# A change to a kernel

A Trainium2 kernel in raw Bass for eight cores. Each change is traced through the code before it is run; then its result is given, and at the end why.

## The inputs

From the reference program:

~~~python
D_MODEL = 1024
BATCH = 8
SEQ = 2048
DEPTH = 1
CHUNK = 64
SSD_HEADS = 16
SSD_HEAD_DIM = 64
SSD_INNER = SSD_HEADS * SSD_HEAD_DIM
SSD_GROUPS = 2
SSD_STATE = 128
SSD_CONV = 4
SSD_SCAN_CHUNK = CHUNK
CONV_DIM = SSD_INNER + 2 * SSD_GROUPS * SSD_STATE
SB_HEADS = 16
SB_HEAD_DIM = 64
SB_INNER = SB_HEADS * SB_HEAD_DIM
SB_BLOCK = 128
N_BRANCH = 2
IN_SIZES = (SSD_INNER, CONV_DIM, SSD_HEADS, SB_INNER, SB_INNER, SB_INNER, SB_INNER, N_BRANCH * D_MODEL)
IN_COLS = sum(IN_SIZES)
EPS = 1e-6
def setup_inputs(seed: int = 0) -> dict:
    key = jax.random.key(seed)
    ks = jax.random.split(key, 16)
    f32 = jnp.float32
    x = jax.random.normal(ks[0], (BATCH, SEQ, D_MODEL), f32)
    norm_pre = 1.0 + 0.05 * jax.random.normal(ks[1], (DEPTH, D_MODEL), f32)
    w_in = jax.random.normal(ks[2], (DEPTH, D_MODEL, IN_COLS), f32) * D_MODEL ** -0.5
    b_gate = 0.02 * jax.random.normal(ks[3], (DEPTH, N_BRANCH * D_MODEL), f32)
    conv_w = jax.random.normal(ks[4], (DEPTH, SSD_CONV, CONV_DIM), f32) * SSD_CONV ** -0.5
    conv_b = 0.02 * jax.random.normal(ks[5], (DEPTH, CONV_DIM), f32)
    u = jax.random.uniform(ks[6], (DEPTH, SSD_HEADS), f32)
    dt0 = jnp.exp(u * (math.log(0.1) - math.log(0.001)) + math.log(0.001))
    dt_bias = dt0 + jnp.log(-jnp.expm1(-dt0))
    a_log = jnp.log(jax.random.uniform(ks[7], (DEPTH, SSD_HEADS), f32, 1.0, 16.0))
    d_skip = 1.0 + 0.05 * jax.random.normal(ks[8], (DEPTH, SSD_HEADS), f32)
    ssd_norm = 1.0 + 0.05 * jax.random.normal(ks[9], (DEPTH, SSD_INNER), f32)
    w_ssd_proj = jax.random.normal(ks[10], (DEPTH, SSD_INNER, D_MODEL), f32) * SSD_INNER ** -0.5
    w_sb_proj = jax.random.normal(ks[11], (DEPTH, SB_INNER, D_MODEL), f32) * SB_INNER ** -0.5
    w_out = jax.random.normal(ks[12], (DEPTH, D_MODEL, D_MODEL), f32) * D_MODEL ** -0.5
    norm_post = 1.0 + 0.05 * jax.random.normal(ks[13], (DEPTH, D_MODEL), f32)
    return {"x": x, "norm_pre": norm_pre, "w_in": w_in, "b_gate": b_gate,
            "conv_w": conv_w, "conv_b": conv_b, "dt_bias": dt_bias, "a_log": a_log,
            "d_skip": d_skip, "ssd_norm": ssd_norm, "w_ssd_proj": w_ssd_proj,
            "w_sb_proj": w_sb_proj, "w_out": w_out, "norm_post": norm_post}
~~~

## The kernel

This version passes the check below. Parts that the changes do not touch are left out, as marked.

~~~python
import numpy as np
import concourse.bass as bass
import concourse.mybir as mybir
from concourse.bass_utils import run_bass_kernel_spmd
F32 = mybir.dt.float32
BF16 = mybir.dt.bfloat16
AF = mybir.ActivationFunctionType
ALU = mybir.AluOpType
L = 2048
D = 1024
NT = 16
EPS = 1e-6
NDMA = 24
C_ZSSD, C_XBC, C_DT, C_Q, C_K, C_V, C_ZSB, C_G = 0, 1024, 2560, 2576, 3600, 4624, 5648, 6672
class Op:
    __slots__ = ("eng", "idx", "signal", "semval")
    def __init__(self, eng, idx):
        self.eng = eng
# ... lines 19 to 21 left out
class Buf:
    __slots__ = ("wr", "rd", "excl")
    def __init__(self, excl=False):
        self.wr = None
        self.rd = {}
        self.excl = excl
class Sched:
    ENG = ["pe", "act", "dve", "pool", "sp"]
    def __init__(self, nc):
# ... lines 31 to 34 left out
        self.sem = {n: nc.alloc_semaphore("s_" + n) for n in ["pe", "act", "dve", "pool"]}
# ... lines 36 to 40 left out
    def _deps(self, eng, reads, writes, extra=()):
        deps = {}
        def add(o):
# ... lines 44 to 70 left out
    def op(self, eng, fn, r=(), w=()):
        waits = self._deps(eng, r, w)
        o = Op(eng, self.cnt[eng])
        self.cnt[eng] += 1
        self.prog[eng].append(("op", waits, fn, o))
        for b in r:
            b.rd[eng] = o
        for b in w:
            b.wr = o
            b.rd = {}
        return o
    def dma(self, q, out, in_, r=(), w=()):
        half = NDMA // 2
        if q == "pool":
            j = half + self.drr_sw % half
            self.drr_sw += 1
        else:
            j = self.drr % half
            self.drr += 1
        key = "dma%d" % j
        extra = [self.dlast[j]] if self.dlast[j] is not None else []
        waits = self._deps(q, r, w, extra)
        o = Op(key, self.dcnt[j])
        self.dcnt[j] += 1
        o.signal = True
        o.semval = 16 * (o.idx + 1)
        self.dlast[j] = o
        self.prog[q].append(("dma", waits, (out, in_, j), o))
        for b in r:
            b.rd[key] = o
        for b in w:
            b.wr = o
            b.rd = {}
        return o
    def wait_ops(self, eng, ops):
        waits = self._deps(eng, (), (), ops)
        self.prog[eng].append(("wait", waits, None, None))
    def fence(self):
        last = []
        for n in ["pe", "act", "dve", "pool"]:
            for kind, waits, fn, o in reversed(self.prog[n]):
                if kind == "op":
                    last.append(o)
                    break
        last += [o for o in self.dlast if o is not None]
        for n in self.ENG:
            self.wait_ops(n, last)
    def _semh(self, o):
        if o.eng.startswith("dma"):
            return self.dsem[int(o.eng[3:])]
        return self.sem[o.eng]
    def emit(self):
# ... lines 123 to 140 left out
        with nc.Block() as block:
            @block.tensor
            def _(e):
                run("pe", e)
            @block.scalar
            def _(e):
                run("act", e)
            @block.vector
            def _(e):
                run("dve", e)
            @block.gpsimd
            def _(e):
                run("pool", e)
            @block.sync
            def _(e):
                run("sp", e)
def make_consts():
    a = np.arange(128)
    ident = (a[:, None] == a[None, :]).astype(np.float32)
# ... lines 160 to 166 left out
NCONST = 7
(CI_ID, CI_LE, CI_GT, CI_ONES, CI_NEGGE, CI_NEGONES, CI_MASKM) = range(7)
def build(dbg=None, upto="all"):
    nc = bass.Bass("TRN2", target_bir_lowering=False)
    dbg = dbg or []
    def din(name, shape):
        return nc.dram_tensor(name, list(shape), F32, kind="ExternalInput").ap()
    x_d = din("x", [L, D])
# ... lines 175 to 178 left out
    cst_d = din("cst", [128, NCONST * 128])
    npre_d = din("npre_pc", [128, 8])
    npost_d = din("npost_bc", [128, D])
    ssdn_d = din("ssdn_bc", [128, D])
    bgate_d = din("bgate_pc", [128, 16])
    convw_d = din("convw_pc", [128, 48])
    convb_d = din("convb_pc", [128, 12])
    hv_d = din("headvec_bc", [128, 48])
    y_d = nc.dram_tensor("y", [L, D], F32, kind="ExternalOutput").ap()
    dbg_d = {}
    for name, shape in dbg:
        dbg_d[name] = nc.dram_tensor("dbg_" + name, list(shape), F32, kind="ExternalOutput").ap()
    K = Sched(nc)
    def sb(name, shape, dt=F32):
        return nc.alloc_sbuf_tensor(name, list(shape), dt)
    cf = sb("cf", [128, NCONST * 128], F32)
    cb = sb("cb", [128, NCONST * 128], BF16)
    B_cf, B_cb = Buf(), Buf()
    def CF(i):
        return cf[:, i * 128:(i + 1) * 128]
# ... lines 199 to 211 stand in the diff
    ps = [psall[:, i, :] for i in range(8)]
# ... lines 213 to 227 stand in the diff
    wrr = [0]
    w_in_v = w_in.rearrange("(c p) e -> p c e", p=128)
    def load_w(segs, src=None):
        i = wrr[0] % 2
        wrr[0] += 1
        srcv = w_in_v if src is None else src
        off = 0
        ops = []
        for si, (c0, n) in enumerate(segs):
            if si == 0:
                o = K.dma("pool", wst[i][:, :, off:off + n], srcv[:, :, c0:c0 + n], w=B_wst[i])
            else:
                o = K.dma("pool", wst[i][:, :, off:off + n], srcv[:, :, c0:c0 + n])
            ops.append(o)
            off += n
        for s in range(4):
# ... lines 244 to 300 stand in the diff
        nc.sbuf_base, nc.sbuf_top = m
    def finish(dumps):
        for it in dumps:
            if it is None:
                continue
            name, ap, bufs = it
            out_ops.append(K.dma("sp", dbg_d[name], ap, r=bufs))
        K.wait_ops("sp", out_ops)
        K.emit()
        return nc
    def dump_bf(name, src_ap, shape, bufs):
        dst = dbg_d[name]
        if len(shape) == 3:
# ... lines 314 to 323 stand in the diff
        for c in range(8):
            K.op("pe", lambda e, c=c: e.matmul(ps[bank][:], lhsT=wt[:, c, coff:coff + 128],
                                                rhs=hT[:, c, g * 512:(g + 1) * 512], start=(c == 0), stop=(c == 7)),
                 r=list(bw) + hT_bufs(g), w=[B_ps[bank]])
    def proj_tok(wt, bw, coff, ncols, t, out_ap, bank):
        for c in range(8):
# ... lines 330 to 335 stand in the diff
    Btok = sb("Btok", [128, NT, 256], BF16)
    B_Btok = [Buf() for _ in range(NT)]
    BT = sb("BT", [128, 2, L], BF16)
# ... lines 339 to 488 stand in the diff
    B_xw = [Buf(), Buf()]
    msc = sb("msc", [128, 256])
    B_msc = Buf()
    seg = [sb("seg%d" % i, [128, 16, 128]) for i in range(2)]
    B_seg = [[Buf(), Buf()] for _ in range(2)]
    def load_seg(c):
        K.dma("sp", seg[c % 2][:].rearrange("p h l -> p (h l)"),
              cs_dr[c * 16:(c + 1) * 16, :].rearrange("h l -> (h l)").unsqueeze(0).to_broadcast([128, 2048]),
              r=[B_csd], w=B_seg[c % 2])
    load_seg(0)
    attnT = sb("attnT", [128, 16, 128], BF16)
    B_attn = [Buf() for _ in range(16)]
# ... lines 501 to 505 left out
    B_gn = [Buf(), Buf()]
# ... lines 507 to 509 left out
    B_prevbf = [Buf(), Buf()]
    sst = sb("sst", [128, 8])
    B_sst = [Buf(), Buf()]
    B_sst2 = Buf()
    def front(c):
        tok = slice(c * 128, (c + 1) * 128)
        xw_, bxw = xw[c % 2], B_xw[c % 2]
# ... lines 517 to 522 stand in the diff
            r=bsg + [B_cs], w=bsg)
        K.op("dve", lambda e: e.tensor_scalar(out=sg[:], in0=sg[:], scalar1=60.0, scalar2=None, op0=ALU.min), r=bsg, w=bsg)
        yield
        for g in range(2):
            K.op("act", lambda e, g=g: e.activation(out=sg[:, g * 8:(g + 1) * 8, :], in_=sg[:, g * 8:(g + 1) * 8, :], func=AF.Exp),
                 r=[bsg[g]], w=[bsg[g]])
        for g in range(2):
            K.op("pe", lambda e, g=g: e.matmul(ps[2][:, g * 128:(g + 1) * 128], lhsT=BT[:, g, tok], rhs=CT[:, g, tok],
                                               start=True, stop=True),
                 r=[B_BT[g], B_CT[g]], w=[B_ps[2]])
        K.op("dve", lambda e: e.tensor_tensor(out=msc[:].rearrange("p (g l) -> p g l", g=2),
                                              in0=ps[2][:, 0:256].rearrange("p (g l) -> p g l", g=2),
                                              in1=CF(CI_LE).unsqueeze(1).to_broadcast([128, 2, 128]), op=ALU.mult),
             r=[B_ps[2], B_cf], w=[B_msc])
        yield
        K.op("dve", lambda e: e.tensor_tensor(
            out=xw_[:].rearrange("p (h d) -> p h d", h=16), in0=xs_tok[:, c, :].rearrange("p (h d) -> p h d", h=16),
            in1=dts[:, 6, c, :].unsqueeze(2).to_broadcast([128, 16, 64]), op=ALU.mult),
            r=[B_xs[c], B_dts], w=[bxw])
        yield
# ... lines 543 to 549 stand in the diff
                out=attnT[:, g * 8:(g + 1) * 8, :], in0=sg[:, g * 8:(g + 1) * 8, :],
                in1=msc[:, g * 128:(g + 1) * 128].unsqueeze(1).to_broadcast([128, 8, 128]), op=ALU.mult),
                r=[bsg[g], B_msc], w=B_attn[g * 8:(g + 1) * 8])
            yield
            for h in range(g * 8, g * 8 + 8):
                K.op("pe", lambda e, h=h, g=g: e.matmul(
                    ps[5 + g][:, (h % 8) * 64:(h % 8 + 1) * 64], lhsT=attnT[:, h, :], rhs=xs_tok[:, c, h * 64:(h + 1) * 64],
                    start=True, stop=True), r=[B_attn[h], B_xs[c]], w=[B_ps[5 + g]])
            yield
        for g in range(2):
            K.op("dve", lambda e, g=g: e.tensor_tensor(out=yA_[:, g * 512:(g + 1) * 512], in0=ps[5 + g][:],
                                                       in1=yA_[:, g * 512:(g + 1) * 512], op=ALU.add),
                 r=[B_ps[5 + g], byA[g]], w=[byA[g]])
            yield
    def back(c):
        tok = slice(c * 128, (c + 1) * 128)
        s_, bs_ = sz[c % 2], B_sz[c % 2]
        xw_, bxw = xw[c % 2], B_xw[c % 2]
        yA_, byA = yA[c % 2], B_yA[c % 2]
        if c > 0:
            for g in range(2):
# ... lines 571 to 573 left out
                K.op("dve", lambda e, g=g: e.tensor_tensor(
# ... lines 575 to 577 left out
                    r=[B_ps[7], B_exa], w=[B_yB[g]])
                yield
        if c < NT - 1:
            for g in range(2):
                bank = 1 if g == 0 else 7
                K.op("pe", lambda e, g=g, bank=bank: e.matmul(
                    ps[bank][:], lhsT=Btok[:, c, g * 128:(g + 1) * 128], rhs=xw_[:, g * 512:(g + 1) * 512], start=True, stop=True),
                    r=[B_Btok[c], bxw], w=[B_ps[bank]])
                pv = prev[:, g * 512:(g + 1) * 512]
                if c == 0:
                    K.op("dve", lambda e, pv=pv, bank=bank: e.tensor_copy(out=pv, in_=ps[bank][:]), r=[B_ps[bank]], w=[B_prev[g]])
                else:
                    K.op("dve", lambda e, pv=pv, g=g: e.tensor_tensor(
                        out=pv.rearrange("p (h d) -> p h d", h=8), in0=pv.rearrange("p (h d) -> p h d", h=8),
                        in1=exa[:, c, 32 + g * 8:32 + (g + 1) * 8].unsqueeze(2).to_broadcast([128, 8, 64]), op=ALU.mult),
                        r=[B_prev[g], B_exa], w=[B_prev[g]])
                    K.op("dve", lambda e, pv=pv, bank=bank: e.tensor_tensor(out=pv, in0=ps[bank][:], in1=pv, op=ALU.add),
                         r=[B_ps[bank], B_prev[g]], w=[B_prev[g]])
# ... lines 596 to 606 stand in the diff
                K.op("dve", lambda e, hs=hs: e.tensor_tensor(out=yA_[:, hs], in0=yA_[:, hs], in1=yB[:, hs], op=ALU.add),
                     r=[byA[g], B_yB[g]], w=[byA[g]])
                yield
        for g in range(2):
            hs = slice(g * 512, (g + 1) * 512)
            K.op("dve", lambda e, hs=hs: e.tensor_tensor(out=yA_[:, hs], in0=yA_[:, hs], in1=s_[:, hs], op=ALU.mult),
                 r=[byA[g], bs_[g]], w=[byA[g]])
            yield
        for g in range(2):
            K.op("act", lambda e, g=g: e.activation(out=yB[:, g * 512:(g + 1) * 512], in_=yA_[:, g * 512:(g + 1) * 512],
                                                    func=AF.Square, accum_out=sst[:, g:g + 1]),
                 r=[byA[g]], w=[B_yB[g], B_sst[g]])
        K.op("act", lambda e: e.activation(out=sst[:, 2:4], in_=sst[:, 0:2], func=AF.Ln, bias=EPS, scale=1.0 / 512),
             r=B_sst, w=[B_sst2])
        K.op("act", lambda e: e.activation(out=sst[:, 4:6], in_=sst[:, 2:4], func=AF.Exp, scale=-0.5), r=[B_sst2], w=[B_sst2])
        yield
        for g in range(2):
# ... lines 624 to 630 stand in the diff
                                                  identity=CB(CI_ID)), r=[B_gn[i // 4], B_cb], w=[B_ps[0]])
        K.op("act", lambda e: e.activation(out=xs_tok[:, c, :], in_=psbf(0), func=AF.Copy), r=[B_ps[0]], w=[B_xs[c]])
        yield
    def interleave(gens, weights):
        active = [[g, w] for g, w in zip(gens, weights)]
        while active:
            for it in list(active):
                for _ in range(it[1]):
# ... lines 639 to 644 left out
    for c in range(NT):
# ... lines 646 to 683 left out
    def inproj_qk(hp, wt, bw):
        par, j = hp % 2, hp % 2
        for g in range(4):
            for kind in range(2):
                proj_feat(wt, bw, kind * 256 + j * 128, g, 7)
                dst, bd = ((kT, B_k), (qT, B_q))[1 - kind]
# ... lines 690 to 697 left out
    def inproj_all():
        for qt in range(4):
            if qt == 0:
                wt, bw = pre_w["ip0a"]
                wt2, bw2 = pre_w["ip0b"]
            else:
                wt, bw = load_w([(C_Q + qt * 256, 256), (C_K + qt * 256, 256)])
# ... lines 705 to 713 left out
    def bg_step(cur):
        k_ = len(done)
# ... lines 716 to 726 left out
    for hp in range(8):
        for Qs in ((3, 0), (2, 1)):
            blocks = []
            fs = 0
            for u, Q in enumerate(Qs):
                nblk = 4 * Q + 4
                for idx in range(nblk):
                    c = nblk - 1 - idx
                    i = c - 4 * Q
                    T = dict(hp=hp, Q=Q, u=u, idx=idx, c=c, i=i, q0=max(i, 0) * 128, fs=None)
# ... lines 737 to 745 left out
    def prep(T):
        hp, q0, c, Q, idx = T["hp"], T["q0"], T["c"], T["Q"], T["idx"]
        par = hp % 2
        b0 = 2 * (T["n"] % 3)
# ... lines 750 to 752 left out
        for a_ in range(2):
# ... lines 754 to 795 left out
    def act(T):
        q0 = T["q0"]
        b0 = 2 * (T["n"] % 3)
        if T["ph"] == 0:
            dst, bd = slot_ap(T)
            fn = AF.Softplus
        else:
            dst, bd = wtb[T["n"] % 3][:, :, q0:512], B_wt[T["n"] % 3]
# ... lines 804 to 813 left out
        for a_ in range(2):
# ... lines 815 to 853 left out
    for hf in range(2):
# ... lines 855 to 859 left out
    for i2 in range(2):
        wt, bw = pre_w["zsb%d" % i2]
        for j in range(4):
            hp = i2 * 4 + j
            for g in range(4):
                k_ = (j * 4 + g) % 2
                bank = 4 * k_
# ... lines 867 to 874 left out
    B_gs = [Buf(), Buf()]
    tt = [sb("tt%d" % i, [128, 512]) for i in range(2)]
    B_tt = [Buf(), Buf()]
    for d in range(8):
        wt, bw = load_w([(C_G + d * 128, 128), (C_G + 1024 + d * 128, 128)])
        if d == 5:
            K.dma("pool", wA[:, :, 0:512], wout_v[:, :, 0:512], w=[B_wA[0]])
        for g in range(4):
            st = (d * 4 + g) % 2
            ba, bb_, bg1, bg2 = 4 * st, 4 * st + 1, 4 * st + 2, 4 * st + 3
            yb = B_xs[4 * g:4 * g + 4]
# ... lines 886 to 889 left out
            ogb = [B_og[hp][a][g] for hp in range(8) for a in range(2)]
            for c in range(8):
                K.op("pe", lambda e, c=c, bb_=bb_, d=d, g=g: e.matmul(
                    ps[bb_][:], lhsT=wB[:, c, d * 128:(d + 1) * 128], rhs=ogT[:, c, g * 512:(g + 1) * 512],
                    start=(c == 0), stop=(c == 7)), r=[B_wB[d // 4]] + ogb, w=[B_ps[bb_]])
            proj_feat(wt, bw, 0, g, bg1)
            proj_feat(wt, bw, 128, g, bg2)
# ... lines 897 to 903 stand in the diff
                                                            op=ALU.add), r=[B_tt[0], B_tt[1]], w=B_mg[4 * g:4 * g + 4])
# ... lines 905 to 910 stand in the diff
    B_fin = [Buf()]
    junk2 = sb("junk2", [128, 512], BF16)
    B_junk2 = Buf()
    st2 = sb("st2", [128, 4 * NT])
    B_st2 = [Buf() for _ in range(NT)]
    for t0_ in range(2):
        K.dma("sp", xb2[t0_][:], x_d[t0_ * 128:(t0_ + 1) * 128, :], w=[B_xb2[t0_]])
    def fin_mm(t):
        b0 = 2 * (t % 3)
        for hf in range(2):
            for c in range(8):
                K.op("pe", lambda e, c=c, hf=hf, bank=b0 + hf: e.matmul(
                    ps[bank][:], lhsT=mergedT[:, c, t * 128:(t + 1) * 128], rhs=wA[:, c, hf * 512:(hf + 1) * 512],
                    start=(c == 0), stop=(c == 7)), r=[B_wA[hf], B_mg[t]], w=[B_ps[b0 + hf]])
    def fin_stats(t):
        b0 = 2 * (t % 3)
        for hf in range(2):
            K.op("act", lambda e, hf=hf, bank=b0 + hf: e.activation(out=junk2[:], in_=ps[bank][:],
                                                                    func=AF.Square, accum_out=st2[:, 4 * t + hf:4 * t + hf + 1]),
                 r=[B_ps[b0 + hf]], w=[B_junk2, B_st2[t]])
        K.op("dve", lambda e: e.tensor_tensor(out=st2[:, 4 * t + 2:4 * t + 3], in0=st2[:, 4 * t:4 * t + 1],
                                              in1=st2[:, 4 * t + 1:4 * t + 2], op=ALU.add), r=[B_st2[t]], w=[B_st2[t]])
        K.op("act", lambda e: e.activation(out=st2[:, 4 * t + 3:4 * t + 4], in_=st2[:, 4 * t + 2:4 * t + 3], func=AF.Ln,
                                           bias=EPS, scale=1.0 / D), r=[B_st2[t]], w=[B_st2[t]])
        K.op("act", lambda e: e.activation(out=st2[:, 4 * t + 2:4 * t + 3], in_=st2[:, 4 * t + 3:4 * t + 4], func=AF.Exp,
                                           scale=-0.5), r=[B_st2[t]], w=[B_st2[t]])
    def fin_apply(t):
        xt, bx = xb2[t % 3], B_xb2[t % 3]
        if t + 2 < NT:
            K.dma("sp", xb2[(t + 2) % 3][:], x_d[(t + 2) * 128:(t + 3) * 128, :], w=[B_xb2[(t + 2) % 3]])
        f_, bf_ = fin[0], B_fin[0]
        b0 = 2 * (t % 3)
        for hf in range(2):
# ... lines 944 to 950 stand in the diff
    fin_mm(1)
    fin_stats(0)
    for t in range(NT):
        if t + 2 < NT:
            fin_mm(t + 2)
        if t + 1 < NT:
            fin_stats(t + 1)
        fin_apply(t)
    K.wait_ops("sp", out_ops)
# ... lines 960 to 991 left out
~~~

## The check

Each version is built for the chip and then run in the instruction-level simulator with its race detector on. The run must end, and the outputs must be finite and agree with the reference within bounds. A version can fail by a data race, a semaphore race, a deadlock, NaN or inf, wrong values, a read of memory that it has not written, or a refusal by the build. The simulator fills memory that was never written with NaN and refuses most reads of bytes that still belong to an earlier tile.

## Change 1, to the kernel above

~~~diff
--- before.py
+++ after.py
@@ -199,13 +199,11 @@
     def CB(i):
         return cb[:, i * 128:(i + 1) * 128]
     npre = sb("npre", [128, 8])
-    npost = sb("npost", [128, D])
-    ssdn = sb("ssdn", [128, D])
     bgate = sb("bgate", [128, 16])
     convw = sb("convw", [128, 48])
     convb = sb("convb", [128, 12])
     hv = sb("hv", [128, 48])
-    B_par = Buf()
+    B_npre, B_bgate, B_convw, B_convb, B_hv, B_npost, B_ssdn = [Buf() for _ in range(7)]
     hT = sb("hT", [128, 8, L], BF16)
     B_hT = [Buf() for _ in range(NT)]
     psall = nc.alloc_psum_tensor("ps", [128, 8, 512], F32)
@@ -213,15 +211,6 @@
     B_ps = [Buf(excl=True) for _ in range(8)]
     def psbf(i):
         return ps[i].bitcast(BF16)
-    def load_consts():
-        K.dma("pool", cb[:], cst_d, w=[B_cb])
-        K.dma("sp", cf[:], cst_d, w=[B_cf])
-        ops_ = []
-        for t_, d_ in [(npre, npre_d), (npost, npost_d), (ssdn, ssdn_d), (bgate, bgate_d),
-                       (convw, convw_d), (convb, convb_d), (hv, hv_d)]:
-            ops_.append(K.dma("sp", t_[:], d_))
-        B_par.wr = ops_[-1]
-        return ops_
     out_ops = []
     wst = [sb("wst%d" % i, [128, 8, 512], BF16) for i in range(2)]
     B_wst = [[Buf() for _ in range(4)] for _ in range(2)]
@@ -244,57 +233,6 @@
             B_wst[i][s].wr = ops[s] if s < len(ops) else ops[0]
         return wst[i], B_wst[i]
     pre_w = {}
-    mA = (nc.sbuf_base, nc.sbuf_top)
-    xbuf = [sb("xbuf%d" % i, [128, D]) for i in range(4)]
-    B_xbuf = [Buf(), Buf(), Buf(), Buf()]
-    hb = [sb("hb%d" % i, [128, D], BF16) for i in range(2)]
-    B_hb = [Buf(), Buf()]
-    junk = sb("junk", [128, D], BF16)
-    B_junk = Buf()
-    stat = sb("stat", [128, 3 * NT])
-    B_stat = [Buf() for _ in range(NT)]
-    def a_stats(t):
-        xt, bx = xbuf[t % 4], B_xbuf[t % 4]
-        K.dma("sp", xt[:], x_d[t * 128:(t + 1) * 128, :], w=[bx])
-        ss = stat[:, 3 * t:3 * t + 1]
-        rms = stat[:, 3 * t + 1:3 * t + 2]
-        rstd = stat[:, 3 * t + 2:3 * t + 3]
-        K.op("dve", lambda e: e.scalar_tensor_tensor(out=junk[:], in0=xt[:], scalar=1.0, in1=xt[:], op0=ALU.mult, op1=ALU.mult,
-                                                     accum_out=ss), r=[bx], w=[B_junk, B_stat[t]])
-        K.op("act", lambda e: e.activation(out=rms, in_=ss, func=AF.Sqrt, bias=EPS, scale=1.0 / D),
-             r=[B_stat[t]], w=[B_stat[t]])
-        K.op("dve", lambda e: e.reciprocal(out=rstd, in_=rms), r=[B_stat[t]], w=[B_stat[t]])
-    def a_apply(t):
-        xt, bx = xbuf[t % 4], B_xbuf[t % 4]
-        rstd = stat[:, 3 * t + 2:3 * t + 3]
-        h_, bh = hb[t % 2], B_hb[t % 2]
-        K.op("act", lambda e: e.activation(out=h_[:], in_=xt[:], func=AF.Copy, scale=rstd), r=[bx, B_stat[t]], w=[bh])
-        pi = t % 2
-        for c in range(8):
-            K.op("pe", lambda e, c=c: e.transpose(out=psbf(pi)[:, c * 128:(c + 1) * 128],
-                                                  in_=h_[:, c * 128:(c + 1) * 128], identity=CB(CI_ID)),
-                 r=[bh, B_cb], w=[B_ps[pi]])
-    def a_evac(t):
-        pi = t % 2
-        K.op("dve", lambda e: e.tensor_tensor(
-            out=hT[:, :, t * 128:(t + 1) * 128],
-            in0=psbf(pi).rearrange("p (c l) -> p c l", c=8),
-            in1=npre[:, :].unsqueeze(2).to_broadcast([128, 8, 128]), op=ALU.mult),
-            r=[B_ps[pi], B_par], w=[B_hT[t]])
-    a_stats(0)
-    a_stats(1)
-    par_ops = load_consts()
-    pre_w["c1"] = load_w([(C_XBC, 512)])
-    K.wait_ops("dve", par_ops)
-    K.wait_ops("act", par_ops)
-    K.wait_ops("pe", par_ops)
-    for t in range(-1, NT):
-        if 0 <= t + 2 < NT:
-            a_stats(t + 2)
-        if 0 <= t + 1 < NT:
-            a_apply(t + 1)
-        if t >= 0:
-            a_evac(t)
     def mark():
         return (nc.sbuf_base, nc.sbuf_top)
     def release(m):
@@ -314,10 +252,6 @@
             dst = dst.rearrange("p (a b) -> p a b", a=shape[1])
         out_ops.append(K.dma("pool", dst, src_ap, r=bufs))
         return None
-    if upto == "A":
-        return finish([dump_bf("hT", hT[:], [128, 8, L], B_hT)])
-    K.fence()
-    release(mA)
     def hT_bufs(g):
         return B_hT[4 * g:4 * g + 4]
     def proj_feat(wt, bw, coff, g, bank):
@@ -330,6 +264,11 @@
             K.op("pe", lambda e, c=c: e.matmul(out_ap, lhsT=hT[:, c, t * 128:(t + 1) * 128],
                                                 rhs=wt[:, c, coff:coff + ncols], start=(c == 0), stop=(c == 7)),
                  r=list(bw) + [B_hT[t]], w=[B_ps[bank]])
+    def copy_op(eng, out_ap, in_ap, r, w):
+        if eng == "act":
+            K.op("act", lambda e: e.activation(out=out_ap, in_=in_ap, func=AF.Copy), r=r, w=w)
+        else:
+            K.op(eng, lambda e: e.tensor_copy(out=out_ap, in_=in_ap), r=r, w=w)
     xs_tok = sb("xs_tok", [128, NT, 1024], BF16)
     B_xs = [Buf() for _ in range(NT)]
     mC = mark()
@@ -339,150 +278,257 @@
     B_BT = [Buf(), Buf()]
     CT = sb("CT", [128, 2, L], BF16)
     B_CT = [Buf(), Buf()]
+    region = sb("region", [128, 4 * D])
+    dts = region[:, 0:1792].rearrange("p (k t h) -> p k t h", k=7, t=NT)
+    B_dts = Buf()
+    exa = region[:, 1792:2560].rearrange("p (t k) -> p t k", t=NT)
+    B_exa = Buf()
+    csT = region[:, 2560:2816].rearrange("p (k l) -> p k l", k=2)
+    B_csT = Buf()
+    aneg = region[:, 2816:2832]
+    B_aneg = Buf()
+    B_cs = Buf()
+    cs_dr = nc.dram_tensor("cs_rows", [256, 128], F32).ap()
+    B_csd = Buf()
+    sz_dr = nc.dram_tensor("sz_rows", [L, 1024], BF16).ap()
+    B_szd = [Buf() for _ in range(NT)]
+    mC1 = mark()
+    xbuf = [region[:, i * D:(i + 1) * D] for i in range(4)]
+    B_xbuf = [Buf(), Buf(), Buf(), Buf()]
+    hb = [sb("hb%d" % i, [128, D], BF16) for i in range(2)]
+    B_hb = [Buf(), Buf()]
+    junk = sb("junk", [128, D], BF16)
+    B_junk = Buf()
+    stat = sb("stat", [128, 2 * NT])
+    B_stat = [Buf() for _ in range(NT)]
     wz = sb("wz", [128, 8, 1040], BF16)
     B_wz = [Buf(), Buf(), Buf()]
-    K.dma("pool", wz[:, :, 1024:1040], w_in_v[:, :, C_DT:C_DT + 16], w=[B_wz[2]])
-    K.dma("pool", wz[:, :, 0:512], w_in_v[:, :, 0:512], w=[B_wz[0]])
-    K.dma("pool", wz[:, :, 512:1024], w_in_v[:, :, 512:1024], w=[B_wz[1]])
-    mC1 = mark()
     xraw = [sb("xraw%d" % i, [128, 3 + L]) for i in range(3)]
     B_xraw = [[Buf() for _ in range(5)] for _ in range(3)]
     acc = [sb("acc%d" % i, [128, L]) for i in range(2)]
     B_acc = [Buf(), Buf()]
     xcT = [sb("xcT%d" % i, [128, L], BF16) for i in range(2)]
     B_xcT = [Buf(), Buf()]
-    for i in range(3):
-        K.op("pool", lambda e, i=i: e.memset(xraw[i][:, 0:3], 0.0), w=[B_xraw[i][4]])
-    evq = [0]
-    def evac_eng():
-        evq[0] += 1
-        return "act" if evq[0] % 2 == 0 else "dve"
-    def copy_op(eng, out_ap, in_ap, r, w):
-        if eng == "act":
-            K.op("act", lambda e: e.activation(out=out_ap, in_=in_ap, func=AF.Copy), r=r, w=w)
-        else:
-            K.op(eng, lambda e: e.tensor_copy(out=out_ap, in_=in_ap), r=r, w=w)
-    c1w = {}
-    def projC(cbk):
-        if cbk == 0:
-            c1w["wt"], c1w["bw"] = pre_w["c1"]
-        elif cbk % 4 == 0:
-            c1w["wt"], c1w["bw"] = load_w([(C_XBC + (cbk // 4) * 512, 512)])
-        wt, bw = c1w["wt"], c1w["bw"]
-        j = cbk % 4
+    zst = [sb("zst%d" % i, [128, 1024], BF16) for i in range(2)]
+    B_zst = [[Buf(), Buf()] for _ in range(2)]
+    def a_load(t):
+        K.dma("sp", xbuf[t % 4], x_d[t * 128:(t + 1) * 128, :], w=[B_xbuf[t % 4]])
+    def a_stats(t):
+        xt, bx = xbuf[t % 4], B_xbuf[t % 4]
+        ss = stat[:, 2 * t:2 * t + 1]
+        rstd = stat[:, 2 * t + 1:2 * t + 2]
+        K.op("act", lambda e: e.activation(out=junk[:], in_=xt, func=AF.Square, scale=1.0 / 32.0, accum_out=ss),
+             r=[bx], w=[B_junk, B_stat[t]])
+        K.op("pool", lambda e: e.tensor_scalar(out=rstd, in0=ss, scalar1=EPS, scalar2=-0.5, op0=ALU.add, op1=ALU.pow),
+             r=[B_stat[t]], w=[B_stat[t]])
+    def a_apply(t):
+        xt, bx = xbuf[t % 4], B_xbuf[t % 4]
+        rstd = stat[:, 2 * t + 1:2 * t + 2]
+        h_, bh = hb[t % 2], B_hb[t % 2]
+        K.op("act", lambda e: e.activation(out=h_[:], in_=xt, func=AF.Copy, scale=rstd), r=[bx, B_stat[t]], w=[bh])
+        pi = t % 2
+        for c in range(8):
+            K.op("pe", lambda e, c=c: e.transpose(out=psbf(pi)[:, c * 128:(c + 1) * 128],
+                                                  in_=h_[:, c * 128:(c + 1) * 128], identity=CB(CI_ID)),
+                 r=[bh, B_cb], w=[B_ps[pi]])
+    def a_evac(t):
+        pi = t % 2
+        K.op("dve", lambda e: e.tensor_tensor(
+            out=hT[:, :, t * 128:(t + 1) * 128],
+            in0=psbf(pi).rearrange("p (c l) -> p c l", c=8),
+            in1=npre[:, :].unsqueeze(2).to_broadcast([128, 8, 128]), op=ALU.mult),
+            r=[B_ps[pi], B_npre], w=[B_hT[t]])
+    xw_blk = {}
+    def proj_g(cbk, g, eng):
+        wt, bw = xw_blk[cbk // 4]
         xi = cbk % 3
-        xr = xraw[xi]
-        for g in range(4):
-            bank = 2 + (cbk * 4 + g) % 4
-            proj_feat(wt, bw, j * 128, g, bank)
-            copy_op("act", xr[:, 3 + g * 512:3 + (g + 1) * 512], ps[bank][:], [B_ps[bank]], [B_xraw[xi][g]])
-    def convC(cbk):
-        xi = cbk % 3
-        ai = cbk % 2
-        xr = xraw[xi]
-        a_ = acc[ai]
+        bank = 2 + (cbk * 4 + g) % 4
+        proj_feat(wt, bw, (cbk % 4) * 128, g, bank)
+        copy_op(eng, xraw[xi][:, 3 + g * 512:3 + (g + 1) * 512], ps[bank][:], [B_ps[bank]], [B_xraw[xi][g]])
+    def z_unit(u):
+        t, hf = u // 2, u % 2
+        bank = 6 + hf
+        proj_tok(wz, [B_wz[hf]], hf * 512, 512, t, ps[bank][:], bank)
+        zs, bz = zst[t % 2], B_zst[t % 2]
+        K.op("act", lambda e: e.activation(out=zs[:, hf * 512:(hf + 1) * 512], in_=ps[bank][:], func=AF.Silu),
+             r=[B_ps[bank]], w=[bz[hf]])
+        if hf == 1:
+            K.dma("sp", sz_dr[t * 128:(t + 1) * 128, :], zs[:], r=bz, w=[B_szd[t]])
+    def ident(cbk):
+        xr, a_ = xraw[cbk % 3], acc[cbk % 2]
         K.op("act", lambda e: e.activation(
             out=a_[:], in_=xr[:, 3:3 + L], func=AF.Identity,
             scale=convw[:, cbk * 4 + 3:cbk * 4 + 4], bias=convb[:, cbk:cbk + 1]),
-            r=B_xraw[xi] + [B_par], w=[B_acc[ai]])
+            r=B_xraw[cbk % 3] + [B_convw, B_convb], w=[B_acc[cbk % 2]])
+    def taps(cbk):
+        xr, a_ = xraw[cbk % 3], acc[cbk % 2]
         for tap in (2, 1, 0):
             K.op("dve", lambda e, tap=tap: e.scalar_tensor_tensor(
                 out=a_[:], in0=xr[:, tap:tap + L], scalar=convw[:, cbk * 4 + tap:cbk * 4 + tap + 1],
                 in1=a_[:], op0=ALU.mult, op1=ALU.add),
-                r=B_xraw[xi] + [B_par, B_acc[ai]], w=[B_acc[ai]])
-        if cbk + 2 < 12:
-            projC(cbk + 2)
+                r=B_xraw[cbk % 3] + [B_convw, B_acc[cbk % 2]], w=[B_acc[cbk % 2]])
+    def conv_dst(cbk):
         if cbk < 8:
-            dst, bd = xcT[ai][:], B_xcT[ai]
-        elif cbk < 10:
-            dst, bd = BT[:, cbk - 8, :], B_BT[cbk - 8]
-        else:
-            dst, bd = CT[:, cbk - 10, :], B_CT[cbk - 10]
-        K.op("act", lambda e: e.activation(out=dst, in_=a_[:], func=AF.Silu), r=[B_acc[ai]], w=[bd])
+            return xcT[cbk % 2][:], B_xcT[cbk % 2]
         if cbk < 10:
-            for half in range(2):
-                pi = half
-                for i in range(8):
-                    t = half * 8 + i
-                    K.op("pe", lambda e, pi=pi, i=i, t=t: e.transpose(
-                        out=psbf(pi)[:, i * 128:(i + 1) * 128], in_=dst[:, t * 128:(t + 1) * 128],
-                        identity=CB(CI_ID)), r=[bd, B_cb], w=[B_ps[pi]])
-                if cbk < 8:
-                    oap = xs_tok[:, half * 8:(half + 1) * 8, cbk * 128:(cbk + 1) * 128]
-                    wb_ = B_xs[half * 8:(half + 1) * 8]
-                else:
-                    oap = Btok[:, half * 8:(half + 1) * 8, (cbk - 8) * 128:(cbk - 7) * 128]
-                    wb_ = B_Btok[half * 8:(half + 1) * 8]
-                copy_op("dve" if half == 0 else "act", oap, psbf(pi).rearrange("p (t l) -> p t l", t=8), [B_ps[pi]], wb_)
-    projC(0)
-    projC(1)
-    for cbk in range(12):
-        convC(cbk)
+            return BT[:, cbk - 8, :], B_BT[cbk - 8]
+        return CT[:, cbk - 10, :], B_CT[cbk - 10]
+    def silu(cbk):
+        dst, bd = conv_dst(cbk)
+        K.op("act", lambda e: e.activation(out=dst, in_=acc[cbk % 2][:], func=AF.Silu), r=[B_acc[cbk % 2]], w=[bd])
+    def trans(cbk):
+        if cbk >= 10:
+            return
+        src, bs = conv_dst(cbk)
+        for half in range(2):
+            for i in range(8):
+                t = half * 8 + i
+                K.op("pe", lambda e, half=half, i=i, t=t: e.transpose(
+                    out=psbf(half)[:, i * 128:(i + 1) * 128], in_=src[:, t * 128:(t + 1) * 128],
+                    identity=CB(CI_ID)), r=[bs, B_cb], w=[B_ps[half]])
+    def trans_evac(cbk):
+        if cbk >= 10:
+            return
+        for half in range(2):
+            ts_ = slice(half * 8, (half + 1) * 8)
+            if cbk < 8:
+                oap, wb_ = xs_tok[:, ts_, cbk * 128:(cbk + 1) * 128], B_xs[ts_]
+            else:
+                oap, wb_ = Btok[:, ts_, (cbk - 8) * 128:(cbk - 7) * 128], B_Btok[ts_]
+            copy_op("dve", oap, psbf(half).rearrange("p (t l) -> p t l", t=8), [B_ps[half]], wb_)
+    def dt_proj():
+        for t in range(NT):
+            proj_tok(wz, [B_wz[2]], 1024, 16, t, ps[6][:, t * 16:(t + 1) * 16], 6)
+        K.op("dve", lambda e: e.tensor_tensor(out=dts[:, 0, :, :], in0=ps[6][:, 0:NT * 16].rearrange("p (t h) -> p t h", t=NT),
+                                              in1=hv[:, 0:16].unsqueeze(1).to_broadcast([128, NT, 16]), op=ALU.add),
+             r=[B_ps[6], B_hv], w=[B_dts] + B_xbuf)
+        K.op("dve", lambda e: e.tensor_scalar(out=dts[:, 2, :, :], in0=dts[:, 0, :, :], scalar1=-1.0, scalar2=None, op0=ALU.mult),
+             r=[B_dts], w=[B_dts])
+        K.op("dve", lambda e: e.tensor_tensor(out=dts[:, 1, :, :], in0=dts[:, 0, :, :], in1=dts[:, 2, :, :], op=ALU.min),
+             r=[B_dts], w=[B_dts])
+    def dt_soft():
+        K.op("act", lambda e: e.activation(out=aneg, in_=hv[:, 16:32], func=AF.Exp), r=[B_hv], w=[B_aneg] + B_xbuf)
+        K.op("act", lambda e: e.activation(out=dts[:, 2, :, :], in_=dts[:, 1, :, :], func=AF.Exp, scale=1.0),
+             r=[B_dts], w=[B_dts])
+        K.op("act", lambda e: e.activation(out=dts[:, 3, :, :], in_=dts[:, 2, :, :], func=AF.Ln, bias=1.0, scale=1.0),
+             r=[B_dts], w=[B_dts])
+        K.op("dve", lambda e: e.tensor_scalar(out=aneg, in0=aneg, scalar1=-1.0, scalar2=None, op0=ALU.mult),
+             r=[B_aneg], w=[B_aneg])
+        K.op("dve", lambda e: e.scalar_tensor_tensor(out=dts[:, 4, :, :].rearrange("p t h -> p (t h)"),
+                                                     in0=dts[:, 0, :, :].rearrange("p t h -> p (t h)"), scalar=0.0,
+                                                     in1=dts[:, 3, :, :].rearrange("p t h -> p (t h)"),
+                                                     op0=ALU.max, op1=ALU.add), r=[B_dts], w=[B_dts])
+        K.op("dve", lambda e: e.tensor_tensor(out=dts[:, 5, :, :], in0=dts[:, 4, :, :],
+                                              in1=aneg.unsqueeze(1).to_broadcast([128, NT, 16]), op=ALU.mult),
+             r=[B_dts, B_aneg], w=[B_dts])
+        K.op("dve", lambda e: e.tensor_scalar(out=dts[:, 2, :, :], in0=dts[:, 4, :, :], scalar1=1e-18, scalar2=None, op0=ALU.max),
+             r=[B_dts], w=[B_dts])
+    def dt_cum():
+        for t in range(NT):
+            bank = 6 + t // 8
+            for k_, ci in enumerate((CI_LE, CI_GT, CI_ONES)):
+                col = (t % 8) * 48 + k_ * 16
+                K.op("pe", lambda e, bank=bank, col=col, ci=ci, t=t: e.matmul(
+                    ps[bank][:, col:col + 16], lhsT=CF(ci), rhs=dts[:, 5, t, :], start=True, stop=True),
+                    r=[B_cf, B_dts], w=[B_ps[bank]])
+        K.op("act", lambda e: e.activation(out=dts[:, 1, :, :], in_=dts[:, 2, :, :], func=AF.Ln), r=[B_dts], w=[B_cs, B_dts])
+        for hb_ in range(2):
+            K.op("act", lambda e, hb_=hb_: e.activation(
+                out=exa[:, hb_ * 8:(hb_ + 1) * 8, :].rearrange("p t k -> p (t k)"), in_=ps[6 + hb_][:, 0:384], func=AF.Exp),
+                r=[B_ps[6 + hb_]], w=[B_exa] + B_xbuf)
+        for hb_ in range(2):
+            K.op("dve", lambda e, hb_=hb_: e.tensor_copy(
+                out=dts[:, 0, hb_ * 8:(hb_ + 1) * 8, :],
+                in_=ps[6 + hb_][:, 0:384].rearrange("p (t k) -> p t k", t=8)[:, :, 0:16]), r=[B_ps[6 + hb_]], w=[B_cs, B_dts])
+    def dt_rows():
+        K.op("dve", lambda e: e.tensor_tensor(out=dts[:, 2, :, :], in0=dts[:, 0, :, :], in1=dts[:, 1, :, :], op=ALU.subtract),
+             r=[B_cs, B_dts], w=[B_cs, B_dts])
+        K.op("dve", lambda e: e.tensor_tensor(out=dts[:, 6, :, :], in0=dts[:, 4, :, :], in1=exa[:, :, 16:32], op=ALU.mult),
+             r=[B_dts, B_exa], w=[B_dts])
+        for k_ in range(2):
+            K.op("pe", lambda e, k_=k_: e.transpose(
+                out=ps[6][:, k_ * 128:(k_ + 1) * 128], in_=dts[:, 0, k_ * 8:(k_ + 1) * 8, :].rearrange("p t h -> p (t h)"),
+                identity=CF(CI_ID)), r=[B_cs, B_cf], w=[B_ps[6]])
+        K.op("dve", lambda e: e.tensor_copy(out=csT, in_=ps[6][:, 0:256].rearrange("p (k l) -> p k l", k=2)),
+             r=[B_ps[6]], w=[B_csT] + B_xbuf)
+        K.dma("sp", cs_dr.rearrange("(k p) l -> p k l", k=2), csT, r=[B_csT], w=[B_csd])
+    a_load(0)
+    K.dma("pool", cb[:], cst_d, w=[B_cb])
+    K.dma("sp", npre[:], npre_d, w=[B_npre])
+    a_load(1)
+    a_load(2)
+    a_load(3)
+    K.dma("sp", convw[:], convw_d, w=[B_convw])
+    K.dma("sp", convb[:], convb_d, w=[B_convb])
+    xw_blk[0] = load_w([(C_XBC, 512)])
+    for i in range(3):
+        K.op("pool", lambda e, i=i: e.memset(xraw[i][:, 0:3], 0.0), w=[B_xraw[i][4]])
+    a_stats(0)
+    a_stats(1)
+    for t in range(-1, NT):
+        if 0 <= t + 2 < NT and t >= 0:
+            a_stats(t + 2)
+        if 0 <= t + 1 < NT:
+            a_apply(t + 1)
+            if t + 5 < NT:
+                a_load(t + 5)
+        if t >= 0:
+            a_evac(t)
+        if t == 6:
+            xw_blk[1] = load_w([(C_XBC + 512, 512)])
+        if t == 11:
+            K.dma("pool", wz[:, :, 1024:1040], w_in_v[:, :, C_DT:C_DT + 16], r=[B_hT[10]], w=[B_wz[2]])
+            for hf in range(2):
+                K.dma("pool", wz[:, :, hf * 512:(hf + 1) * 512], w_in_v[:, :, hf * 512:(hf + 1) * 512], w=[B_wz[hf]])
+        if t >= 4 and t % 4 < 3:
+            proj_g(t % 4, t // 4 - 1, "dve" if t % 4 == 1 else "act")
+    K.dma("sp", hv[:], hv_d, w=[B_hv])
+    K.dma("sp", cf[:], cst_d, w=[B_cf])
+    K.dma("sp", bgate[:], bgate_d, w=[B_bgate])
+    for cbk in range(3):
+        proj_g(cbk, 3, "act")
+    if upto == "A":
+        return finish([dump_bf("hT", hT[:], [128, 8, L], B_hT)])
+    zq = list(range(32))
+    def z_units(n):
+        for _ in range(n):
+            if zq:
+                z_unit(zq.pop(0))
+    ident(0)
+    for i in range(12):
+        taps(i)
+        if i + 1 < 12:
+            ident(i + 1)
+        nb = i + 2
+        if 3 <= nb < 12:
+            proj_g(nb, 0, "act")
+            proj_g(nb, 1, "act")
+            if nb == 4:
+                xw_blk[2] = load_w([(C_XBC + 1024, 512)])
+        if i >= 1:
+            trans(i - 1)
+            trans_evac(i - 1)
+        if 3 <= nb < 12:
+            z_units(1)
+            proj_g(nb, 2, "act")
+            proj_g(nb, 3, "act")
+            z_units(1)
+        if i == 1:
+            dt_proj()
+        elif i == 2:
+            dt_soft()
+        elif i == 3:
+            dt_cum()
+        elif i == 4:
+            dt_rows()
+        if i == 0 or i >= 10:
+            z_units(4 if i == 0 else 5)
+        silu(i)
+    trans(11)
     K.fence()
     release(mC1)
-    dts = sb("dts", [128, 7, NT, 16])
-    B_dts = Buf()
-    exa = sb("exa", [128, NT, 48])
-    B_exa = Buf()
-    aneg = sb("aneg", [128, 16])
-    B_aneg = Buf()
-    K.op("act", lambda e: e.activation(out=aneg[:], in_=hv[:, 16:32], func=AF.Exp), r=[B_par], w=[B_aneg])
-    K.op("dve", lambda e: e.tensor_scalar(out=aneg[:], in0=aneg[:], scalar1=-1.0, scalar2=None, op0=ALU.mult),
-         r=[B_aneg], w=[B_aneg])
-    for t in range(NT):
-        proj_tok(wz, [B_wz[2]], 1024, 16, t, ps[2][:, t * 16:(t + 1) * 16], 2)
-    K.op("dve", lambda e: e.tensor_tensor(out=dts[:, 0, :, :], in0=ps[2][:, 0:NT * 16].rearrange("p (t h) -> p t h", t=NT),
-                                          in1=hv[:, 0:16].unsqueeze(1).to_broadcast([128, NT, 16]), op=ALU.add),
-         r=[B_ps[2], B_par], w=[B_dts])
-    K.op("dve", lambda e: e.tensor_scalar(out=dts[:, 2, :, :], in0=dts[:, 0, :, :], scalar1=-1.0, scalar2=None, op0=ALU.mult),
-         r=[B_dts], w=[B_dts])
-    K.op("dve", lambda e: e.tensor_tensor(out=dts[:, 1, :, :], in0=dts[:, 0, :, :], in1=dts[:, 2, :, :], op=ALU.min),
-         r=[B_dts], w=[B_dts])
-    K.op("act", lambda e: e.activation(out=dts[:, 2, :, :], in_=dts[:, 1, :, :], func=AF.Exp, scale=1.0),
-         r=[B_dts], w=[B_dts])
-    K.op("act", lambda e: e.activation(out=dts[:, 3, :, :], in_=dts[:, 2, :, :], func=AF.Ln, bias=1.0, scale=1.0),
-         r=[B_dts], w=[B_dts])
-    K.op("dve", lambda e: e.scalar_tensor_tensor(out=dts[:, 4, :, :].rearrange("p t h -> p (t h)"),
-                                                 in0=dts[:, 0, :, :].rearrange("p t h -> p (t h)"), scalar=0.0,
-                                                 in1=dts[:, 3, :, :].rearrange("p t h -> p (t h)"),
-                                                 op0=ALU.max, op1=ALU.add), r=[B_dts], w=[B_dts])
-    K.op("dve", lambda e: e.tensor_tensor(out=dts[:, 5, :, :], in0=dts[:, 4, :, :],
-                                          in1=aneg[:, :].unsqueeze(1).to_broadcast([128, NT, 16]), op=ALU.mult),
-         r=[B_dts, B_aneg], w=[B_dts])
-    for t in range(NT):
-        bank = 3 + t // 8
-        for k_, ci in enumerate((CI_LE, CI_GT, CI_ONES)):
-            col = (t % 8) * 48 + k_ * 16
-            K.op("pe", lambda e, bank=bank, col=col, ci=ci, t=t: e.matmul(
-                ps[bank][:, col:col + 16], lhsT=CF(ci), rhs=dts[:, 5, t, :], start=True, stop=True),
-                r=[B_cf, B_dts], w=[B_ps[bank]])
-    for hb_ in range(2):
-        K.op("act", lambda e, hb_=hb_: e.activation(
-            out=exa[:, hb_ * 8:(hb_ + 1) * 8, :].rearrange("p t k -> p (t k)"), in_=ps[3 + hb_][:, 0:384], func=AF.Exp),
-            r=[B_ps[3 + hb_]], w=[B_exa])
-    K.op("dve", lambda e: e.tensor_tensor(out=dts[:, 6, :, :], in0=dts[:, 4, :, :], in1=exa[:, :, 16:32], op=ALU.mult),
-         r=[B_dts, B_exa], w=[B_dts])
-    B_cs = Buf()
-    for hb_ in range(2):
-        K.op("dve", lambda e, hb_=hb_: e.tensor_copy(
-            out=dts[:, 0, hb_ * 8:(hb_ + 1) * 8, :],
-            in_=ps[3 + hb_][:, 0:384].rearrange("p (t k) -> p t k", t=8)[:, :, 0:16]), r=[B_ps[3 + hb_], B_dts], w=[B_cs])
-    csT = sb("csT", [128, 2, 128])
-    B_csT = Buf()
-    for k_ in range(2):
-        K.op("pe", lambda e, k_=k_: e.transpose(
-            out=ps[5][:, k_ * 128:(k_ + 1) * 128], in_=dts[:, 0, k_ * 8:(k_ + 1) * 8, :].rearrange("p t h -> p (t h)"),
-            identity=CF(CI_ID)), r=[B_cs, B_cf], w=[B_ps[5]])
-    K.op("dve", lambda e: e.tensor_copy(out=csT[:], in_=ps[5][:, 0:256].rearrange("p (k l) -> p k l", k=2)),
-         r=[B_ps[5]], w=[B_csT])
-    cs_dr = nc.dram_tensor("cs_rows", [256, 128], F32).ap()
-    B_csd = Buf()
-    K.dma("sp", cs_dr.rearrange("(k p) l -> p k l", k=2), csT[:], r=[B_csT], w=[B_csd])
-    K.op("dve", lambda e: e.tensor_scalar(out=dts[:, 2, :, :], in0=dts[:, 4, :, :], scalar1=1e-18, scalar2=None, op0=ALU.max),
-         r=[B_dts], w=[B_cs])
-    K.op("act", lambda e: e.activation(out=dts[:, 1, :, :], in_=dts[:, 2, :, :], func=AF.Ln), r=[B_cs], w=[B_cs])
-    K.op("dve", lambda e: e.tensor_tensor(out=dts[:, 2, :, :], in0=dts[:, 0, :, :], in1=dts[:, 1, :, :], op=ALU.subtract),
-         r=[B_cs], w=[B_cs])
+    ssdn = sb("ssdn", [128, D])
+    K.dma("sp", ssdn[:], ssdn_d, w=[B_ssdn])
     sz = [sb("sz%d" % i, [128, 1024], BF16) for i in range(2)]
     B_sz = [[Buf(), Buf()], [Buf(), Buf()]]
     xw = [sb("xw%d" % i, [128, 1024], BF16) for i in range(2)]
@@ -517,6 +563,7 @@
         yA_, byA = yA[c % 2], B_yA[c % 2]
         if c + 1 < NT:
             load_seg(c + 1)
+        K.dma("sp", sz[c % 2][:], sz_dr[c * 128:(c + 1) * 128, :], r=[B_szd[c]], w=B_sz[c % 2])
         sg, bsg = seg[c % 2], B_seg[c % 2]
         K.op("dve", lambda e: e.tensor_tensor(
             out=sg[:], in0=sg[:], in1=dts[:, 2, c, :].unsqueeze(2).to_broadcast([128, 16, 128]), op=ALU.subtract),
@@ -543,7 +590,7 @@
         K.op("dve", lambda e: e.tensor_tensor(
             out=yA_[:].rearrange("p (h d) -> p h d", h=16), in0=xs_tok[:, c, :].rearrange("p (h d) -> p h d", h=16),
             in1=hv[:, 32:48].unsqueeze(2).to_broadcast([128, 16, 64]), op=ALU.mult),
-            r=[B_xs[c], B_par], w=byA)
+            r=[B_xs[c], B_hv], w=byA)
         yield
         for g in range(2):
             K.op("dve", lambda e, g=g: e.tensor_tensor(
@@ -596,11 +643,6 @@
                 K.op("act", lambda e, pv=pv, g=g: e.activation(out=prevbf[:, g * 512:(g + 1) * 512], in_=pv, func=AF.Copy),
                      r=[B_prev[g]], w=[B_prevbf[g]])
                 yield
-        for hf in range(2):
-            proj_tok(wz, [B_wz[hf]], hf * 512, 512, c, ps[hf][:], hf)
-            K.op("act", lambda e, hf=hf: e.activation(out=s_[:, hf * 512:(hf + 1) * 512], in_=ps[hf][:], func=AF.Silu),
-                 r=[B_ps[hf]], w=[bs_[hf]])
-        yield
         if c > 0:
             for g in range(2):
                 hs = slice(g * 512, (g + 1) * 512)
@@ -624,7 +666,7 @@
             K.op("dve", lambda e, g=g: e.scalar_tensor_tensor(
                 out=gn[:, g * 512:(g + 1) * 512], in0=yA_[:, g * 512:(g + 1) * 512], scalar=sst[:, 4 + g:5 + g],
                 in1=ssdn[:, g * 512:(g + 1) * 512], op0=ALU.mult, op1=ALU.mult),
-                r=[byA[g], B_sst2, B_par], w=[B_gn[g]])
+                r=[byA[g], B_sst2, B_ssdn], w=[B_gn[g]])
             yield
         for i in range(8):
             K.op("pe", lambda e, i=i: e.transpose(out=psbf(0)[:, i * 128:(i + 1) * 128], in_=gn[:, i * 128:(i + 1) * 128],
@@ -897,7 +939,7 @@
             for k_, (bg, bo) in enumerate(((bg1, ba), (bg2, bb_))):
                 K.op("act", lambda e, k_=k_, bg=bg, d=d: e.activation(
                     out=gs[k_][:], in_=ps[bg][:], func=AF.Sigmoid, bias=bgate[:, k_ * 8 + d:k_ * 8 + d + 1], scale=1.0),
-                    r=[B_ps[bg], B_par], w=[B_gs[k_]])
+                    r=[B_ps[bg], B_bgate], w=[B_gs[k_]])
                 K.op("dve", lambda e, k_=k_, bo=bo: e.tensor_tensor(out=tt[k_][:], in0=ps[bo][:], in1=gs[k_][:], op=ALU.mult),
                      r=[B_ps[bo], B_gs[k_]], w=[B_tt[k_]])
             K.op("dve", lambda e, d=d, g=g: e.tensor_tensor(out=mergedT[:, d, g * 512:(g + 1) * 512], in0=tt[0][:], in1=tt[1][:],
@@ -905,6 +947,8 @@
     K.dma("pool", wA[:, :, 512:1024], wout_v[:, :, 512:1024], w=[B_wA[1]])
     K.fence()
     release(mF1)
+    npost = sb("npost", [128, D])
+    K.dma("sp", npost[:], npost_d, w=[B_npost])
     xb2 = [sb("xb2_%d" % i, [128, D]) for i in range(3)]
     B_xb2 = [Buf(), Buf(), Buf()]
     fin = [sb("fin0", [128, D])]
@@ -944,7 +988,7 @@
             K.op("dve", lambda e, hf=hf, bank=b0 + hf: e.scalar_tensor_tensor(
                 out=f_[:, hf * 512:(hf + 1) * 512], in0=ps[bank][:], scalar=st2[:, 4 * t + 2:4 * t + 3],
                 in1=npost[:, hf * 512:(hf + 1) * 512],
-                op0=ALU.mult, op1=ALU.mult), r=[B_ps[b0 + hf], B_st2[t], B_par], w=[bf_])
+                op0=ALU.mult, op1=ALU.mult), r=[B_ps[b0 + hf], B_st2[t], B_npost], w=[bf_])
         K.op("dve", lambda e: e.tensor_tensor(out=xt[:], in0=f_[:], in1=xt[:], op=ALU.add), r=[bf_, bx], w=[bx])
         out_ops.append(K.dma("sp", y_d[t * 128:(t + 1) * 128, :], xt[:], r=[bx]))
     fin_mm(0)
~~~

### Trace

1. The hunks in order.
   - Constants: `npost` and `ssdn` leave the persistent area. `B_par` splits into seven Bufs. `load_consts` goes.
   - Phase A's `xbuf`, `hb`, `junk`, `stat` and its loop go, with three `wait_ops`, one `K.fence()` and `release(mA)`.
   - `copy_op` moves up.
   - `region` [128, 4096] F32 now holds `dts`, `exa`, `csT`, `aneg` and the four `xbuf` views. `sz_dr` in DRAM and `zst` are new.
   - Phases A and C1, the z projection and the dt chain are woven together over banks 0-1, 2-5 and 6-7.
   - `ssdn` is allocated after `release(mC1)`. `front` loads `sz` from DRAM, and `back` loses its projection.
   - `npost` is allocated after `release(mF1)`. The remaining edits rename read Bufs.

2. Space in the merged phases A and C1, in bytes per partition.
   - Small tensors: cf 3584, cb 1792, npre 32, bgate 64, convw 192, convb 48, hv 192, which make 5904.
   - hT 32768, wst 16384 and xs_tok 32768 bring it to 87824. Btok, BT and CT (24576) make 112400, and region 16384 makes 128784.
   - hb 4096, junk 2048, stat 128 and wz 16640 make 151696. xraw 3 × 8204 = 24612 makes 176308.
   - acc 16384, xcT 8192 and zst 4096 make 204980.
   - The Trainium skill's SBUF page gives about 208 KiB usable. That leaves about 7,800, and padding of a few dozen tiles does not fill it.
   - The scan phase loses 8192 (npost and ssdn) and 16640 (wz), and gains 5056 (region over the old 11328) and 4096 (ssdn). The final phase loses 4096 (ssdn) and otherwise only moves npost. No phase overflows by the printed lines.

3. x loads. Loads 0-3 come first. At t=-1, `a_apply(0)` is followed by `a_load(4)` into xbuf[0]. At t=5, apply(6) is followed by load(10) into xbuf[2]. At t=10, load(15) goes into xbuf[3] after apply(11). Each load has `w=[B_xbuf[t % 4]]`, so it waits for the Act reads. Stats 0 and 1 precede the loop; t=0 issues stats(2) and t=13 issues stats(15). Every apply has its stats.

4. Is the new rms right? Square with `scale=1.0 / 32.0` sums x²/1024, the mean. Pool then forms (mean + EPS)^-0.5, the same value as before. Pool touches SBUF only, and the operands are [128,1] F32. `r=[B_stat[t]]` orders Act to Pool, and Act's Copy waits for Pool through the same Buf. `junk` is bf16, while `accum_out` goes to F32 `stat`. The Trainium skill does not say whether Pool takes `ALU.pow`; this is a residual risk.

5. Do removed waits expose constants? `npre` is read with `B_npre`, `convw` and `convb` with their own Bufs, `hv` with `B_hv` in dt_proj, dt_soft and front, `bgate` with `B_bgate`, `cf` with `B_cf`, and `cb` with `B_cb`. Each DMA now carries its own `w`, so the Buf's writer is that DMA itself. The printed reads are covered.

6. Projections in the loop. t=4,5,6 give cbk 0,1,2 at g=0; t=8,9,10 give g=1; t=12,13,14 give g=2. The g=3 calls follow the loop. At t=4, g=0 needs hT 0-3, evacuated by t=3. The bank is 2 + (4·cbk + g) % 4 = 2 + g, separate from transposes in 0 and 1. Columns 0:3 of xraw are memset under `B_xraw[i][4]`, which the conv reads include.

7. Conv rotation.
   - i=0: taps(0) reads xraw[0]; ident(1) reads xraw[1]; nb=2 is already projected.
   - i=1: nb=3 writes xraw[0], whose reader taps(0) is recorded. i=9: nb=11 writes xraw[2], last read by taps(8).
   - acc[(i+1)%2] is rewritten by ident(i+1) after silu(i-1) was issued, and `B_acc` holds the read.
   - xcT[i%2] is rewritten by silu(i) after trans(i-2), issued in iteration i-1.
   - trans runs for 0 to 9 at i=1 to 10. trans(10) and trans(11) return at once, so `trans(11)` without an evacuation loses nothing.

8. Weights. Block 0 goes to wst[0] and block 1 to wst[1] at t=6. Block 2 returns to wst[0] at nb=4, after all of nb=3, the last user of block 0. `w=B_wst[i]` waits for PE's reads. nb=4 to 7 read block 1 and nb=8 to 11 read block 2. Three loads leave `wrr` at 3, as before.

9. Could Pool deadlock on the DMA with `r=[B_hT[10]]`? It is queued at t=11, after stats(13) on Pool. B_hT[10] comes from Dve's evac(10), which needs nothing later on Pool. Every wait here names an earlier recorded operation, so no cycle forms.

10. z units. i=0 takes 4; i=1 to 9 take 2 each, 18; i=10 and 11 take 5 each, 10. The sum is 32. Unit 0 uses bank 6 and zst[0][:, 0:512]; unit 31 uses bank 7 and zst[1][:, 512:1024]. The store has `r=bz`, and the rewrite two tokens later waits for it through `w=[bz[hf]]`. The lambdas capture locals of each call.

11. Does dt data overwrite live x tiles? dts spans floats 0-1791, exa 1792-2559, csT 2560-2815 and aneg 2816-2831. dt_proj runs at i=1 with `w=[B_dts] + B_xbuf`, after all applies are recorded. aneg, exa and csT carry B_xbuf too. Later dts writes follow B_dts. No x tile is read afterwards.

12. dt order. dts 2 is -x, then Exp, then Ln to dts 3. Only then does Dve put max(dt, 1e-18) into dts 2, under B_dts. Ln of it goes to dts 1 in dt_cum, and dt_rows subtracts it from dts 0. Could the Ln write outrun PE reads of dts 5? It writes another plane, and it waits through B_dts anyway. The transposes read dts 0 under B_cs, whose last writer is the Dve subtraction, later on Dve than both copies. Values match the old chain.

13. Banks 6 and 7 have shared users: z, dt_proj, dt_cum and dt_rows. All list `B_ps[6]` or `B_ps[7]`. In dt_proj each 8-matmul group closes before the next start, so the Trainium skill's PSUM rule on a later `first_mm` clearing an open group's bits is not triggered. In dt_cum, Act and Dve both read a bank; the Bufs are `excl=True`, but the body of `_deps` is left out, so their treatment is not visible here.

14. The fence before `release(mC1)` gathers the last compute operation of each engine and every `dlast`, the z stores included. `ssdn` and `sz` may then reuse those bytes. `region` lies below mC1 and survives. The fence dropped after phase A guarded a release that is gone too.

15. `front(c)` loads sz[c % 2] with `r=[B_szd[c]]`, so DRAM row block c is complete. `back(c)` multiplies under `bs_[g]`, which the DMA set through `w=B_sz[c % 2]`. A front running beside back(c-1) uses the other slot. The exact order at line 644 onward is left out. npost is loaded after its fence and read under `B_npost`.

16. Weighing: no ordering, coverage or value fault was found. The riskiest access is dts over the x buffers, closed by `w=[B_dts] + B_xbuf`. What remains is Pool's `pow` and the unprinted tails. The forecast is a pass.

Verdict before the run: it passes the check (chance of passing: 85 in 100).

### Result

The version was refused by the build.

~~~text
AssertionError: tensor_scalar on nc.gpsimd: op0=add and op1=pow must each be one of bypass, add, subtract, mult, max, min, is_equal, is_gt, is_ge, is_le, is_lt, the Pool engine's TENSOR_SCALAR op set (neuron-cc: NCC_IXCG966 "Instruction engine check failed (Pool)"; a bit-vector op pair is a Vector-engine-only form there, NCC_IBIR766). not_equal and the bit-vector ops run on nc.vector.tensor_scalar; divide, pow, mod and abs_max on neither engine's tensor_scalar
  line 151, in emit: @block.gpsimd
  line 153, in _: run("pool", e)
  line 135, in run: ins = fn(e)
[cut]
~~~

## Trying a fix

Step 4 left Pool's `ALU.pow` open as a risk; the build refuses it. The message names `tensor_scalar` on `nc.gpsimd` with op0=add and op1=pow, raised while `emit` runs the "pool" program. That is the added line in `a_stats`, `scalar1=EPS, scalar2=-0.5, op0=ALU.add, op1=ALU.pow`. Of its pair, `add` is in the listed Pool set and `pow` is not. The message, cut after its traceback, adds that `pow` runs on neither engine's `tensor_scalar`, so moving the line to Dve fails too. A repair has to supply (mean + EPS)^-0.5 in column 2t+1 by other instructions: Act's `Sqrt` with `bias=EPS`, in place on `ss`, then Dve's `reciprocal` into `rstd`. The old kernel used that pair. No other printed line uses `pow`.

~~~diff
--- before.py
+++ after.py
@@ -320,6 +320,7 @@
         K.op("act", lambda e: e.activation(out=junk[:], in_=xt, func=AF.Square, scale=1.0 / 32.0, accum_out=ss),
              r=[bx], w=[B_junk, B_stat[t]])
-        K.op("pool", lambda e: e.tensor_scalar(out=rstd, in0=ss, scalar1=EPS, scalar2=-0.5, op0=ALU.add, op1=ALU.pow),
+        K.op("act", lambda e: e.activation(out=ss, in_=ss, func=AF.Sqrt, bias=EPS, scale=1.0),
              r=[B_stat[t]], w=[B_stat[t]])
+        K.op("dve", lambda e: e.reciprocal(out=rstd, in_=ss), r=[B_stat[t]], w=[B_stat[t]])
     def a_apply(t):
         xt, bx = xbuf[t % 4], B_xbuf[t % 4]
~~~

Both replacement instructions passed in the earlier kernel, and `ss` already holds the mean, so `scale=1.0` keeps the value. `B_stat[t]` orders Square, Sqrt, reciprocal and Copy. `stat` stays at 2 columns per token, so space is unchanged. Every wait names an earlier recorded operation, so the added Dve instruction closes no cycle. The build stopped before any simulation; a hidden race or an unprinted use of a removed name remains possible. Chance of passing: 82 in 100.

The patched version passed the check.

The run confirms that Act's `Sqrt` and Dve's `reciprocal` cure the fault, and the check found no second one; the patched version was not run on a chip. It gives up one part of the change, the move of this step to Pool. "Both replacement instructions passed in the earlier kernel" is too strong: there `Sqrt` had `out=rms` and `scale=1.0 / D`, not the in-place form. The printed code shows no other place to mend.

## Why change 1 failed

The builder's engine check decides the case: each of `op0` and `op1` must belong to the set that the engine accepts for that instruction form, whatever the operands hold. It acts when `emit` executes `ins = fn(e)`, so neither a Buf nor a wait could matter. Before the change these lines were safe because the root was an Act function and the inverse Dve's own `reciprocal`, with no ALU power at all.

On a chip. The build refuses this version, so no program exists and nothing reaches a chip.

The trace in hindsight. Step 4 went wrong. It reached the exact line and established the formula and the SBUF placement, then called Pool's `ALU.pow` a residual risk and left it there. Legality of a new operation on its engine was treated as a small residue at a chance of 85.

The printed code offered a warning: the diff removes an Act `Sqrt` and a Dve `reciprocal`, and puts in their place a Pool `tensor_scalar` with `pow`. No printed line of the earlier kernel uses `pow` or a Pool `tensor_scalar`; its only printed Pool compute operation is `memset`. Nothing printed that had passed supported the new form, and no loop or order had to be traced to see that.

Step 16 repeated the misweighing: it called dts over the x buffers the riskiest access and put `pow` among what remains. The byte total 204980, the 32 z units and the buffer rotations recount correctly. The refusal is not evidence on them, but the patched version keeps those lines and passed.

To carry over. When a change moves arithmetic to another engine or introduces a new ALU operation, check each of `op0` and `op1` against the set that this engine accepts for this instruction form. A form that no passing line uses deserves a real share of the doubt.
